# A change to a kernel

A Trainium2 kernel in Tile. Each change is traced through the code before it is run; then its result is given, and at the end why.

## The inputs

From the reference program:

~~~python
D_MODEL = 1024
BATCH = 1
SEQ = 256
DEPTH = 2
N_HEADS = 8
N_KV_HEADS = 2
HEAD_DIM = 64
Q_PER_KV = N_HEADS // N_KV_HEADS
ATTN_WIDTH = N_HEADS * HEAD_DIM
KV_WIDTH = N_KV_HEADS * HEAD_DIM
N_BRANCH = 3
CMP_LEN = 32
CMP_STRIDE = 16
CMP_HIDDEN = 128
SEL_LEN = 64
SEL_TOPK = 16
N_LOCAL_SEL = 2
WINDOW = 512
Q_BLOCK = 64
CONV_WIDTH = D_MODEL // 2
CONV_KERNEL = 31
MIX_WIDTH = ATTN_WIDTH + CONV_WIDTH
IN_WIDTH = ATTN_WIDTH + 6 * KV_WIDTH + N_HEADS * N_BRANCH + 2 * CONV_WIDTH
ROPE_THETA = 500000.0
ROPE_DIM = HEAD_DIM // 4
D_FF = 7 * D_MODEL // 2
N_EXPERTS = 8
TOP_K = 2
MOE_BLOCK = 128
EPS = 1e-6
GRID_W = 64
CTX_LEN = 256
N_MIXERS = 4
ROPE_THETA_2 = 10000.0
NEG_INF = -1e30
Q_BLOCK_2 = 128
D_FF_2 = -(-(8 * D_MODEL) // (3 * 256)) * 256
SWA_HEADS = D_MODEL // HEAD_DIM
SWA_KV_HEADS = 4
SWA_WINDOW = 128
NA_HEADS = D_MODEL // HEAD_DIM
NA_KH = 8
NA_KW = 16
NA_QCB = 16
NA_SLAB = 2 * NA_KW
POOL_WINDOWS = (2, 4, 8, 16)
POOL_GROUPS = len(POOL_WINDOWS)
def setup_inputs(seed=0):
    out = dict(first_inputs(seed))
    for name, value in second_inputs(seed + 1).items():
        if name != "x":
            out[name + "_2"] = value
    return out
def setup_inputs(seed=0):
    import zlib
    import numpy as np
    out = dict(_drawn_inputs(seed))
    spreads = {}
    factors = {'q_norm_g': 5.591,
     'k_norm_g': 4.055,
     'cmp_pos_k': 7.355,
     'conv_ln_b': 3.106,
     'b_ada_2': 6.117,
     'g_mix_2': 8.0,
     'g_ffn_2': 3.683,
     'swa_g_q_2': 8.0,
     'swa_g_k_2': 8.0,
     'swa_sink_2': 8.0,
     'na_g_q_2': 8.0,
     'na_g_k_2': 8.0,
     'na_rpb_2': 8.0}
    for name, (base, spread) in spreads.items():
        noise = np.random.default_rng([zlib.crc32(name.encode()), seed]).standard_normal(out[name].shape)
        drawn = base * np.exp(spread * noise) if base else spread * noise
        out[name] = jnp.asarray(drawn.astype(out[name].dtype))
    for name, factor in factors.items():
        out[name] = (out[name] * factor).astype(out[name].dtype)
    return out
~~~

## The kernel

This version passes the check below. Parts that the changes do not touch are left out, as marked.

~~~python
from contextlib import ExitStack
import math
import numpy as np
import concourse.bass as bass
import concourse.tile as tile
from concourse import mybir
F32 = mybir.dt.float32
F32R = mybir.dt.float32r
BF16 = mybir.dt.bfloat16
I32 = mybir.dt.int32
AF = mybir.ActivationFunctionType
OP = mybir.AluOpType
AX = mybir.AxisListType
PSUM = bass.MemoryType.PSUM
D = 1024
S = 256
HD = 64
# ... lines 18 to 21 left out
NE = 8
CONST_COLS = {}
def _const_array():
    parts = []
    pos = 0
# ... lines 27 to 52 left out
    rp = np.zeros((128, 2, 2, 2, 16), np.float32)
    for t in range(2):
        tok = t * 128 + p
# ... lines 56 to 72 left out
class Net:
# ... lines 74 to 78 left out
        self.ctx = ctx
        self.loaded = []
        self.more = None
        P = lambda name, **kw: ctx.enter_context(tc.tile_pool(name=name, **kw))
# ... lines 83 to 90 left out
    def mm(self, name="mm", dt=F32):
        return self.ps.tile([128, 512], dt, tag="mm", bufs=4, name=name)
    def load(self, src, pool=None, bufs=0):
# ... lines 94 to 97 left out
        raw = (pool or self.wp).tile([128, 4, 512], F32, tag="raw", bufs=bufs or self.nraw, name="raw")
# ... lines 99 to 101 left out
    def slab(self, src, nk, n, name="w"):
        nc = self.nc
        res = []
        for k0 in range(0, nk, 4):
            kk = min(4, nk - k0)
            raw = self.loaded.pop(0) if self.loaded else self.load(src[k0 * 128:(k0 + kk) * 128, :])
            for i in range(0, kk, 2):
                hi = self.wp.tile([128, 2, 512], F32R, tag="whi", bufs=self.nhi, name=name + "_hi")
# ... lines 110 to 115 left out
    def slab256(self, src, name="w"):
        nc = self.nc
        raw = self.wp.tile([128, 4, 512], F32, tag="raw", bufs=self.nraw, name=name + "_raw")
# ... lines 119 to 121 left out
        for i in range(2):
            hl = [self.wp.tile([128, 2, 512], F32R, tag=tag, bufs=self.nhi, name=name + tag) for tag in ("whi", "wlo")]
# ... lines 124 to 128 left out
        mm = self.nc.tensor.matmul
        mm(out, lh, rh, start=start, stop=False, **kw)
        mm(out, ll, rh, start=False, stop=False, **kw)
        mm(out, lh, rl, start=False, stop=stop, **kw)
    def split(self, hi, lo, src):
        self.nc.scalar.activation(hi, src, AF.Copy)
        self.nc.vector.tensor_tensor(lo, src, hi.bitcast(F32), op=OP.subtract)
# ... lines 136 to 170 left out
        self.col = {}
# ... lines 172 to 196 left out
        pt = self.mm()
# ... lines 198 to 215 left out
        nc.vector.tensor_tensor(rw, rw, bc(self.col[("ffn_norm_g", 1)][:, :, None], [128, 8, NE]), op=OP.mult)
# ... lines 217 to 221 left out
    def rope_tables(self, z):
# ... lines 223 to 225 left out
        pos = a["positions"]
        nc.sync.dma_start(pi[:, 0:2], pos.rearrange("o (t p) -> p (o t)", p=128))
        for h in range(2):
            nc.sync.dma_start(pi[15 * h:15 * h + 15, 2:3],
                                bass.AP(tensor=pos.tensor, offset=pos.offset + 31, ap=[[16, 15], [1, 1]]))
# ... lines 231 to 242 left out
        for i, shift in ((0, 0.25), (1, 0.0)):
# ... lines 244 to 246 left out
            nc.vector.tensor_scalar(n, n, magic, None, op0=OP.subtract)
# ... lines 248 to 255 left out
    def rstd_of(self, ss, shape, n, eng, name="rstd"):
# ... lines 257 to 259 left out
        self.rsqrt(r, v, *(self.small.tile(shape, F32, tag=f"rs{i}{shape[-1]}", name="rst") for i in "tu"), eng)
# ... lines 261 to 278 left out
            e.tensor_scalar(t, t, -0.5, 1.5, op0=OP.mult, op1=OP.add)
            e.tensor_tensor(r, t, r, op=OP.mult)
    def row_rstd(self, x, pool):
        nc = self.nc
        sq = pool.tile([128, D], F32, tag="s4", bufs=3, name="sqj")
# ... lines 284 to 295 stand in the diff
                    r = self.rstd_of(ss, [128, 1], D, nc.vector)
                    nc.vector.tensor_scalar(xs[t], h[:, t], r, None, op0=OP.mult)
                for k in range(0, 8, 2):
                    pt = self.mm("xt")
                    for i in range(2):
                        for t in range(2):
                            o = 256 * i + 128 * t
                            nc.tensor.transpose(pt[:, o:o + 128], xs[t][:, (k + i) * 128:(k + i + 1) * 128], self.ident)
                    dst = [z[:, k:k + 2, t0 * 128:t0 * 128 + 256] for z in (xh, xl)]
                    p2 = pt.rearrange("p (i t) -> p i t", i=2)
                    if b is None:
                        for i in range(2):
                            nc.scalar.activation(dst[0][:, i], p2[:, i], AF.Copy, scale=a[:, k + i:k + i + 1])
# ... lines 309 to 315 stand in the diff
                                                 bias=b[:, k + i:k + i + 1])
                        else:
                            nc.vector.tensor_scalar(v[:, i], p2[:, i], a[:, k + i:k + i + 1], b[:, k + i:k + i + 1],
                                                    op0=OP.mult, op1=OP.add)
                    self.split(dst[0], dst[1], v)
    def mcol(self, i, who, part):
        o = 48 * who + 8 * part
        return self.mcols[:, i, o:o + 8]
    def to_T(self, hi, lo, src, t, T=None):
        nc = self.nc
        for h in range(2):
# ... lines 327 to 331 left out
            self.split(hi[:, 4 * h:4 * h + 4, t * 128:(t + 1) * 128], lo[:, 4 * h:4 * h + 4, t * 128:(t + 1) * 128], v)
    def brow(self, pool, src, n, tag, bufs=1, eng=None):
        t = pool.tile([128, n], F32, tag=tag, bufs=bufs, name=tag)
        (eng or self.nc.gpsimd).dma_start(t, bass.AP(tensor=src.tensor, offset=src.offset, ap=[[0, 128], [1, n]]))
        return t
    def head_rms(self, pool, v, gains, tag="hsq", bufs=1, eng="PP"):
        nc = self.nc
        H = v.shape[1]
        sq = pool.tile([128, H, HD], F32, tag=tag, bufs=bufs, name="hsq")
        nc.scalar.activation(sq, v, AF.Square)
        ss = self.small.tile([128, H], F32, tag=f"hss{H}", name="hss")
        nc.vector.tensor_reduce(ss, sq, axis=AX.X, op=OP.add)
# ... lines 344 to 348 left out
    def sigmoid_(self, out, x):
        nc = self.nc
        nc.scalar.activation(out, x, AF.Tanh, scale=0.5)
        nc.vector.tensor_scalar(out, out, 0.5, 0.5, op0=OP.mult, op1=OP.add)
    def mixer1(self, l):
        nc, a, tc = self.nc, self.a, self.tc
        P = 128
        x = self.x
        with ExitStack() as es:
            pool = es.enter_context(tc.tile_pool(name=f"mix{l}", bufs=1))
            if l == 0:
                g_row = self.brow(pool, a["attn_norm_g"][l], D, "s4", 3, nc.sync)
            xh = pool.tile([P, 8, S], F32R, tag="xh", name="xh")
            xl = pool.tile([P, 8, S], F32R, tag="xl", name="xl")
            w_in = a["w_in"][l]
            if l:
                self.norm_T(xh, xl, [(x, 0, self.col[("attn_norm_g", 1)], None)], pool, "s4", 3)
            for t in range(2 - 2 * l):
                r = self.row_rstd(x[:, t], pool)
                xs = pool.tile([P, D], F32, tag="s4", bufs=3, name="xs")
                nc.vector.scalar_tensor_tensor(xs, x[:, t], r, g_row, op0=OP.mult, op1=OP.mult)
                self.to_T(xh, xl, xs, t)
# ... lines 371 to 375 left out
            w0 = self.slab(w_in[:, 512:1024], 8, 512, "wkv")
# ... lines 377 to 384 left out
            w0 = self.slab(w_in[:, 1024:1304], 8, 280, "wkw")
# ... lines 386 to 389 left out
            w0 = self.slab(w_in[:, 0:512], 8, 512, "wq")
# ... lines 391 to 400 left out
            for t in range(2):
                self.head_rms(pool, pr[:, t], [(0, 8, qg), (8, 10, kg[:, 64:128]), (10, 12, kg[:, 128:192])], "s4", 3)
                self.rope16(pool, pr[:, t], self.rope1[:, 0, t], self.rope1[:, 1, t], P)
                hl = pool.tile([P, 8, 2, HD], F32R, tag="s4", bufs=3, name="hl")
# ... lines 405 to 452 left out
        P = 128
# ... lines 454 to 482 left out
        mm = self.nc.tensor.matmul
        mm(out, wh, xh, start=start, stop=False, **kw)
        mm(out, wh, xl, start=False, stop=False, **kw)
        mm(out, wl, xh, start=False, stop=stop, **kw)
# ... lines 487 to 489 left out
    def rope16(self, pool, v, cos, sin, np_):
        nc = self.nc
        H = v.shape[1]
# ... lines 493 to 505 left out
        P = 128
# ... lines 507 to 533 left out
        P = 128
        pt = self.mm("pt")[:, :384]
# ... lines 536 to 543 left out
    def compress(self, l, pool, cv, kg):
        nc, a = self.nc, self.a
        P = 128
        R = pool.tile([P, 2, 16, 32], F32, name="cmpr")
        for t in range(2):
# ... lines 549 to 552 left out
            for i in range(2):
                dst = R[0:HD, i, :, :30].rearrange("p l (h n) -> p l h n", h=2)
                m = 8 if t == 0 else 7
                nc.vector.tensor_copy(dst[:, :, :, 8 * t:8 * t + m], src[:, i, :, :, :m])
                dst = R[HD:P, i, :, :30].rearrange("p l (h n) -> p l h n", h=2)
# ... lines 558 to 583 left out
        pos = self.small.tile([P, 2], F32, tag="cpos", name="cpos")
# ... lines 585 to 591 left out
        nc.scalar.activation(t1, t1, AF.Tanh, scale=math.sqrt(2.0 / math.pi))
# ... lines 593 to 603 left out
        pt = self.mm("kct", F32R)
# ... lines 605 to 621 left out
    def head_rms30(self, pool, kc, g):
        nc = self.nc
        sq = pool.tile([128, HD], F32, name="sq30")
# ... lines 625 to 630 left out
        P = 128
# ... lines 632 to 639 left out
        pt = self.mm("cv")
# ... lines 641 to 645 left out
    def conv(self, l, pool, xh, xl, parts):
        nc = self.nc
        P = 128
# ... lines 649 to 674 left out
        sq = pool.tile([P, 4, S], F32, tag="s4", bufs=3, name="csq")
# ... lines 676 to 679 left out
        rs = pool.tile([P, 4, S], F32, tag="s4", bufs=3, name="crs")
        nc.vector.tensor_scalar(rs[:, 1], pv[:, :S], EPS, None, op0=OP.add)
        self.rsqrt(rs[:, 0], rs[:, 1], rs[:, 2], rs[:, 3], nc.vector)
        rs = rs[:, 0]
# ... lines 684 to 687 left out
        nc.scalar.activation(sq, y, AF.Tanh, scale=0.5)
        nc.vector.tensor_scalar(sq, sq, 0.5, 0.5, op0=OP.mult, op1=OP.add)
        nc.vector.tensor_tensor(y, y, sq, op=OP.mult)
        mh, ml = (pool.tile([P, 4, S], F32R, tag=tag, name="mc" + tag) for tag in ("xh", "xl"))
        self.split(mh, ml, y)
        parts.append((mh, ml))
    def ffn_in(self, xh, xl, wg, wu, T, hh, hl, pool):
        nc = self.nc
        P = 128
        nj = wg[0][0].shape[-1] // P
        si = []
        for w in (wg, wu):
            per = 512 // T
            bk = [b[:, i * T:(i + 1) * T] for b in [self.mm("gu") for _ in range(0, nj, per)] for i in range(per)]
            for k in range(8):
                for j in range(nj):
                    js = slice(j * P, (j + 1) * P)
                    self.mm3w(bk[j], w[k][0][:, js], w[k][1][:, js], xh[:, k, :T], xl[:, k, :T], k == 0 and j % per == 0,
                              k == 7, skip_group_check=True)
            for j in range(nj):
# ... lines 708 to 710 left out
                else:
                    nc.vector.tensor_tensor(si[j], si[j], bk[j], op=OP.mult)
                    self.split(hh[:, j, :T], hl[:, j, :T], si[j])
    def ffn1(self):
        nc, a, tc = self.nc, self.a, self.tc
        P = 128
        x = self.x
        with tc.tile_pool(name="ffn1", bufs=1) as pool:
            xh = pool.tile([P, 8, S], F32R, name="xh")
            xl = pool.tile([P, 8, S], F32R, name="xl")
            self.norm_T(xh, xl, [(x, 0, self.col[("ffn_norm_g", 0)], None)], pool, "s4", 3)
# ... lines 722 to 724 left out
            def down(s, hh, hl):
                for n in range(2):
                    w = self.slab(wd[s * 512:(s + 1) * 512, n * 512:(n + 1) * 512], 4, 512, "wd")
                    yield 0
                    for t in range(2):
                        for k in range(4):
                            self.mm3(acc[t][n], hh[:, k, t * P:(t + 1) * P], hl[:, k, t * P:(t + 1) * P], w[k][0],
                                     w[k][1], s == 0 and k == 0, s == ns - 1 and k == 3)
            prev = None
            for s in range(ns):
                hh = pool.tile([P, 4, S], F32R, tag="hh", bufs=2, name="hh")
                hl = pool.tile([P, 4, S], F32R, tag="hl", bufs=2, name="hl")
                c = slice(s * 512, (s + 1) * 512)
                sg = self.slab(wg[:, c], 8, 512, "wg")
                yield 1
                su = self.slab(wu[:, c], 8, 512, "wu")
                yield 1
                self.ffn_in(xh, xl, sg, su, S, hh, hl, pool)
                if prev:
                    yield from down(*prev)
                prev = (s, hh, hl)
            yield from down(*prev)
            for t in range(2):
# ... lines 748 to 754 stand in the diff
        wg, wu, wd = a["moe_w_gate"][0], a["moe_w_up"][0], a["moe_w_down"][0]
        with tc.tile_pool(name="moe", bufs=1) as pool:
            raws = [(w[0], h, c) for c in (0, 512) for w in (wg, wu) for h in (0, 512)]
            raws += [(wd[0], 0, 0), (wd[0], 0, 512), (wg[0], 0, 1024), (wg[0], 512, 1024)]
            def ahead(n):
                for _ in range(n):
                    w, h, c = raws.pop(0)
                    loaded.append(self.load(w[h:h + 512, c:c + 512]))
# ... lines 763 to 770 stand in the diff
            with tc.tile_pool(name="route", bufs=1) as rp:
                xh = rp.tile([P, 8, S], F32R, name="xh")
                xl = rp.tile([P, 8, S], F32R, name="xl")
                for h in range(2):
                    for t in range(2):
                        pt = self.mm("xt")
                        for k in range(4):
                            nc.tensor.transpose(pt[:, k * P:(k + 1) * P], x[:, t, (4 * h + k) * P:(4 * h + k + 1) * P], self.ident)
                        o = slice(t * P, (t + 1) * P)
                        self.split(xh[:, 4 * h:4 * h + 4, o], xl[:, 4 * h:4 * h + 4, o], pt.rearrange("p (k t) -> p k t", k=4))
# ... lines 781 to 804 stand in the diff
        P = 128
        x = self.x
        wg, wu, wd = a["moe_w_gate"][0], a["moe_w_up"][0], a["moe_w_down"][0]
        ns = DFF // 512
        most = nc.values_load(cnt[0:1, 0:1], min_val=0, max_val=S)
        with tc.If(most > P):
            with tc.tile_pool(name="over", bufs=1) as pool:
                no = pool.tile([P, 1], F32, name="no")
                nc.vector.memset(no, -1.0)
                with tc.For_i(0, NE, 1) as e:
                    nc.vector.tensor_scalar(no, no, 1.0, None, op0=OP.add)
                    pick = pool.tile([P, NE], F32, name="pick")
                    nc.vector.tensor_scalar(pick, self.c["iota"][:, :NE], no, None, op0=OP.is_equal)
                    pe = pool.tile([P, 2, 2], F32, name="pe")
                    tmp = pool.tile([P, 2, NE], F32, name="ptmp")
                    for i, z in enumerate((pos, gate)):
                        nc.vector.tensor_tensor(tmp, z, bc(pick[:, None, :], [P, 2, NE]), op=OP.mult)
                        nc.vector.tensor_reduce(pe[:, i], tmp, axis=AX.X, op=OP.add)
                    nc.vector.tensor_scalar(pe[:, 0], pe[:, 0], -128.0, None, op0=OP.add)
                    oh = pool.tile([P, 2, P], F32R, name="ooh")
                    ohT = pool.tile([P, 2, P], F32R, name="oohT")
                    for t in range(2):
                        nc.vector.tensor_scalar(oh[:, t], self.c["iota"], pe[:, 0, t:t + 1], None, op0=OP.is_equal)
                    pt = self.mm("oht", F32R)
                    for t in range(2):
                        nc.tensor.transpose(pt[:, t * P:(t + 1) * P], oh[:, t], self.identr)
# ... lines 831 to 853 stand in the diff
                        for w_, first in ((wg, True), (wu, False)):
                            pt = self.mm("gu")
                            for k0 in range(0, 8, 4):
                                for k, w in enumerate(weights(dyn(w_, slice(k0 * P, (k0 + 4) * P), c)), k0):
                                    self.mm3(pt, eh[:, k], el[:, k], *w, k == 0, k == 7)
                            if first:
# ... lines 860 to 863 left out
                        hl = pool.tile([P, 4, P], F32R, tag="ohl", name="ohl")
# ... lines 865 to 867 left out
                        self.split(hh, hl, pt.rearrange("p (j t) -> p j t", j=4))
                        for n in range(2):
                            for k, w in enumerate(weights(dyn(wd, c, slice(n * 512, (n + 1) * 512)))):
                                self.mm3(y[n], hh[:, k], hl[:, k], *w, s == 0 and k == 0,
                                         s == ns - 1 and k == 3)
                    yh, yl = (pool.tile([P, 4, P], F32R, tag=y, name=y).rearrange("p j t -> p (j t)") for y in ("ohh", "ohl"))
                    for n in range(2):
                        o = slice(n * 512, (n + 1) * 512)
                        self.split(yh, yl, y[n])
                        for t in range(2):
                            pt = self.mm("cmb")
                            nc.tensor.matmul(pt, ohT[:, t], yh, start=True, stop=False)
                            nc.tensor.matmul(pt, ohT[:, t], yl, start=False, stop=True)
                            nc.vector.scalar_tensor_tensor(x[:, t, o], pt, pe[:, 1, t:t + 1], x[:, t, o], op0=OP.mult,
                                                           op1=OP.add)
    def route(self, rp, xh, xl, rs, gate, pos, cnt):
        nc, a = self.nc, self.a
        P = 128
        pl = self.mm("lgT")
        for k in range(8):
            for i, z in enumerate((xh, xl)):
                nc.tensor.matmul(pl[:2 * NE, :S], self.router[:, k], z[:, k], start=k + i == 0, stop=k + i == 8)
        lT = rp.tile([2 * NE, S], F32, name="lT")
        nc.vector.tensor_copy(lT, pl[:2 * NE, :S])
        pt = self.mm("lg")
        for t in range(2):
            nc.tensor.matmul(pt[:, t * NE:(t + 1) * NE], lT[:, t * P:(t + 1) * P], self.fold, start=True, stop=True)
        lg = rp.tile([P, 2, NE], F32, name="lg")
        nc.vector.tensor_copy(lg, pt[:, :2 * NE].rearrange("p (t e) -> p t e", t=2))
        gr = rp.tile([P, 2, NE, NE], F32, name="gr")
        eq = rp.tile([P, 2, NE, NE], F32, name="eq")
        sh = [P, 2, NE, NE]
# ... lines 900 to 903 left out
        nc.vector.tensor_tensor(m64(eq), m64(eq), bc(self.c["before"][:, None, :], [P, 2, 64]), op=OP.mult)
        nc.vector.tensor_tensor(gr, gr, eq, op=OP.add)
        rk = rp.tile([P, 2, NE], F32, name="rk")
        nc.vector.tensor_reduce(rk, gr, axis=AX.X, op=OP.add)
        sel = rp.tile([P, 2, NE], F32, name="sel")
        nc.vector.tensor_scalar(sel, rk, 1.5, None, op0=OP.is_lt)
        selb = rp.tile([P, 2, NE], BF16, name="selb")
        nc.vector.tensor_copy(selb, sel)
        pp = self.mm("pos")
# ... lines 913 to 917 left out
        nc.vector.scalar_tensor_tensor(pos, pp[:, :16].rearrange("p (t e) -> p t e", t=2), 1.0, sel, op0=OP.add,
                                       op1=OP.mult)
        nc.vector.tensor_scalar(pos, pos, -1.0, None, op0=OP.add)
        cf = rp.tile([P, 1], F32, name="cf")
        nc.vector.tensor_reduce(cf, pp[:, 16:24], axis=AX.X, op=OP.max)
        nc.vector.tensor_copy(cnt, cf)
        mx = rp.tile([P, 2], F32, name="lmx")
        nc.vector.tensor_reduce(mx, lg, axis=AX.X, op=OP.max)
        nc.vector.tensor_tensor(gate, lg, bc(mx[:, :, None], [P, 2, NE]), op=OP.subtract)
        for t in range(2):
            nc.scalar.activation(gate[:, t], gate[:, t], AF.Exp, scale=rs[t])
        nc.vector.tensor_tensor(gate, gate, sel, op=OP.mult)
        nc.vector.tensor_reduce(mx, gate, axis=AX.X, op=OP.add)
        nc.vector.reciprocal(mx, mx)
        nc.vector.tensor_tensor(gate, gate, bc(mx[:, :, None], [P, 2, NE]), op=OP.mult)
    def gather(self, pool, th, tl, pos, e):
        nc = self.nc
        P = 128
        oh = pool.tile([P, 2, 2, P], F32R, tag="oh", bufs=2, name="oh")
        for i in range(2):
            for t in range(2):
# ... lines 939 to 954 stand in the diff
        wg, wu, wd = a["moe_w_gate"][0], a["moe_w_up"][0], a["moe_w_down"][0]
        ns = DFF // 512
        ya, ohTs = {}, {}
        def turned(oh):
            ohT = pool.tile([P, 2, 2, P], F32R, tag="ohT", bufs=2, name="ohT")
            pt = self.mm("oht", F32R)
            for i in range(2):
                for t in range(2):
                    nc.tensor.transpose(pt[:, (2 * i + t) * P:(2 * i + t + 1) * P], oh[:, t, i, :], self.identr)
            nc.scalar.copy(ohT, pt.bitcast(F32).rearrange("p (e t s) -> p e t s", e=2, t=2))
            return ohT
        def proj(w, e):
            pt = self.mm("gu")
            eh, el = xe[e]
            for k in range(8):
                self.mm3(pt, eh[:, k, :], el[:, k, :], w[k][0], w[k][1], k == 0, k == 7)
            return pt
        def turn(s, h):
            hh = pool.tile([P, 4, P], F32R, tag="hh", bufs=2, name="hh")
            hl = pool.tile([P, 4, P], F32R, tag="hl", bufs=2, name="hl")
# ... lines 975 to 977 left out
            self.split(hh, hl, pt.rearrange("p (j t) -> p j t", j=4))
            return hh, hl
        def down(e, s, hT):
            if s == 0:
                ya[e] = [self.acc("y0"), self.acc("y1")]
            hh, hl = hT
            for n in range(2):
                w = self.slab(wd[e][s * 512:(s + 1) * 512, n * 512:(n + 1) * 512], 4, 512, "wd")
                for k in range(4):
                    self.mm3(ya[e][n], hh[:, k, :], hl[:, k, :], w[k][0], w[k][1], s == 0 and k == 0,
                             s == ns - 1 and k == 3)
        def combine(e):
            yh = pool.tile([P, D], F32R, tag="yh", bufs=1, name="yh")
            yl = pool.tile([P, D], F32R, tag="yl", bufs=1, name="yl")
            for n in range(2):
                o = slice(n * 512, (n + 1) * 512)
                self.split(yh[:, o], yl[:, o], ya[e][n])
            for n in range(2):
                o = slice(n * 512, (n + 1) * 512)
                for t in range(2):
                    pt = self.mm("cmb")
                    nc.tensor.matmul(pt, ohTs[e][:, e % 2, t, :], yh[:, o], start=True, stop=False)
                    nc.tensor.matmul(pt, ohTs[e][:, e % 2, t, :], yl[:, o], start=False, stop=True)
                    nc.vector.scalar_tensor_tensor(x[:, t, o], pt, gate[:, t, e:e + 1], x[:, t, o], op0=OP.mult,
                                                   op1=OP.add)
        prev = None
        for e in range(NE):
            if e % 2 == 0:
                if e:
                    oh, xe = self.gather(xpool, th, tl, pos, e)
                ohTs[e] = ohTs[e + 1] = turned(oh)
            for s in range(ns):
                c = slice(s * 512, (s + 1) * 512)
                pg = proj(w0 or self.slab(wg[e][:, c], 8, 512, "wg"), e)
# ... lines 1012 to 1017 stand in the diff
                nc.vector.tensor_tensor(h, h, pu, op=OP.mult)
                if prev:
                    down(prev[0], prev[1], hT)
                    if prev[1] == ns - 1:
# ... lines 1022 to 1026 left out
    def ada_setup(self):
# ... lines 1028 to 1031 left out
        i0 = self.col["c"]
# ... lines 1033 to 1037 left out
        self.mod = self.dram.tile([2, 2, 6 * D], F32, name="mod")
        self.mcols = const.tile([128, 2, 96], F32, name="mcols")
    def ada(self, pool, i, own=0):
# ... lines 1041 to 1043 left out
        scratch = lambda: pool.tile([128, 16, HD], F32, tag="hsq", bufs=1, name="ada").rearrange("p h d -> p (h d)")
# ... lines 1045 to 1064 left out
        yield
        start()
        for s in range(12):
            if s:
                yield
            pt = self.mm("ada")
# ... lines 1071 to 1084 left out
        pt = self.mm("mr")
# ... lines 1086 to 1099 left out
        h, l = (pool.tile(y.shape, F32R, name=f"part{i}{c}") for c in "hl")
# ... lines 1101 to 1103 left out
    def last_tok(self, weights, f, tiles):
        for n in range(2):
            o = slice(n * 512, (n + 1) * 512)
            w = weights(o)
            for ts in (tiles,) if n == 0 else [(t,) for t in tiles]:
# ... lines 1109 to 1113 left out
                for b, t in zip(bk, ts):
                    yield o, t, b
    def proj256(self, w, xs, order, dst):
        for n in order:
            b = self.acc("pj")
            xh, xl = xs[n]
            for t in range(2):
                if t or n != order[0]:
                    yield
                o = slice(t * 128, (t + 1) * 128)
                for k in range(8):
                    self.mm3(b[:, 256 * t:256 * t + 256], xh[:, k, o], xl[:, k, o], w[k][0], w[k][1], k == 0, k == 7)
            self.nc.scalar.copy(dst[:, 2 * n:2 * n + 2].rearrange("p t h d -> p (t h d)"), b)
    def rope_axial(self, pool, v):
        nc = self.nc
        sh = [128, 2, 4, 2, 16]
        rp = self.c["rope2"].rearrange("p (t i a f) -> p t i a f", t=2, i=2, a=2)
        cb, sb = bc(rp[:, :, 0, None], sh), bc(rp[:, :, 1, None], sh)
# ... lines 1132 to 1138 left out
        nc.vector.tensor_tensor(x1, x1, t2, op=OP.subtract)
        nc.vector.tensor_tensor(x2, x2, t1, op=OP.add)
    @staticmethod
    def all(gen):
        for _ in gen:
            pass
    @staticmethod
    def pipeline(units, fill, steps, lead=0):
        last, n = None, 0
        for _ in range(lead):
            next(fill, None)
        u = next(units)
        while u:
            probs, pv = u
            p = probs()
            for _ in range(steps[n % len(steps)]):
# ... lines 1155 to 1161 left out
    def heads_pv(self, pool, out, v, p, chunks, perm, first, last):
        P = 128
        for i in range(0, chunks, 2):
# ... lines 1165 to 1169 left out
                        self.nc.tensor.transpose(pt[:, (2 * k + t) * P:(2 * k + t + 1) * P], p[j](t, i + k), perm)
                z.append(pool.tile([P, 512], F32, tag="pT", bufs=self.npT, name="pT"))
                self.copy_pT(z[-1], pt)
            for k in range(2):
                self.pair(out, [v(i + k, j) for j in range(2)], [y[:, 256 * k:256 * k + 256] for y in z], first and i + k == 0,
# ... lines 1175 to 1189 stand in the diff
            nsink = pool.tile([P, 16], F32, name="nsink")
            nc.gpsimd.tensor_scalar(nsink, sink, -1.0, None, op0=OP.mult)
            wq = a["swa_w_qkv_2"][0]
            kk = pool.tile([P, 4, 4, HD], F32, name="kk")
            v = pool.tile([P, 4, 4, HD], F32, name="v")
            wk, w0 = (self.slab256(wq[:, o:o + 256], "wk") for o in (1024, 0))
            q0 = pool.tile([P, 4, 4, HD], F32, tag="qr", bufs=2, name="qr")
            self.all(self.proj256(wk, xs, (1,), kk))
            self.all(self.proj256(w0, xs, (1,), q0))
            self.all(self.proj256(wk, xs, (0,), kk))
# ... lines 1200 to 1202 left out
            pool = es2.enter_context(tc.tile_pool(name="swa_a", bufs=1))
# ... lines 1204 to 1206 left out
            def queries():
                for g in range(4):
                    if g == 0:
                        qr = q0
                        yield from self.proj256(w0, xs, (0,), qr)
                    else:
                        qr = main.tile([P, 4, 4, HD], F32, tag="qr", bufs=2, name="qr")
                        yield from self.proj256(self.slab256(wq[:, g * 256:(g + 1) * 256], "wq"), xs, (1, 0), qr)
# ... lines 1215 to 1217 left out
                    if g == 0:
                        yield
                        yield from self.proj256(self.slab256(wq[:, 1280:1536], "wv"), xs, (1, 0), v)
            def units():
                for g in range(4):
# ... lines 1223 to 1226 left out
                    for c in range(2):
                        if g + c == 0 or c and g < 3:
                            kT[g + c] = keys(g + c)
                        yield from pair(g, c, kT[g], q[g])
            def keys(g):
                kT = pool.tile([P, 2, 512], F32R, tag="kT", bufs=2, name="kT")
                kl = pool.tile([P, 4, 2, 2, HD], F32R, tag="kq", bufs=1, name="kl")
                self.split(kl[:, :, 0], kl[:, :, 1], bc(kk[:, :, g, None, :], [P, 4, 2, HD]))
                for i in range(2):
# ... lines 1236 to 1238 left out
                    nc.scalar.copy(kT[:, i], pt.bitcast(F32))
                return kT
            def pair(g, c, kT, qr):
                ql = pool.tile([P, 4, 2, 2, HD], F32R, tag="kq", bufs=1, name="ql")
                self.split(ql[:, :, :, 0], ql[:, :, :, 1], qr[:, :, 2 * c:2 * c + 2])
# ... lines 1244 to 1287 left out
        nc.vector.tensor_tensor(xs, t, xs, op=OP.add)
    def swa_probs(self, pool, hg, ctx, q, kT, sink, nsink):
        nc = self.nc
        P = 128
# ... lines 1292 to 1319 left out
    def na(self, hc):
        nc, a, tc = self.nc, self.a, self.tc
        P = 128
        x = self.x
        with ExitStack() as es:
            pool = es.enter_context(tc.tile_pool(name="na", bufs=1))
            xs = [[pool.tile([P, 8, 256], F32R, tag=z + "lc"[who], name=z) for z in ("xh", "xl")] for who in range(2)]
# ... lines 1327 to 1408 left out
        P = 128
# ... lines 1410 to 1426 left out
    def ffn2(self, i, hc):
        nc, a, tc = self.nc, self.a, self.tc
        P = 128
        T = 512 if hc is not None else 256
        nt = T // P
        x = self.x
        with ExitStack() as es:
            pool = es.enter_context(tc.tile_pool(name=f"ffn2{i}x", bufs=1))
            xh = pool.tile([P, 8, T], F32R, name="xh")
            xl = pool.tile([P, 8, T], F32R, name="xl")
# ... lines 1437 to 1440 left out
            g = [self.brow(pool, self.mod[i, who, 5 * D:6 * D], D, f"g{who}", 1, nc.sync) for who in range(nt // 2)]
            y = pool.tile([P, nt, D], F32, name="y")
            res = lambda t, o: (x, hc)[t // 2][:, t % 2, o]
            cuts = [(c, min(512, DFF2 - c)) for c in range(0, DFF2, 512)]
            last = len(cuts) - 1
            def down(s, c, n, hh, hl):
                for o in (slice(0, 512), slice(512, 1024)):
                    w = self.slab(wd[c:c + n, o], n // P, 512, "wd")
                    yield 1
                    for t, b in enumerate(self.proj_tok(w, hh, hl, range(nt), 512)):
# ... lines 1451 to 1454 left out
            todo = [(t, slice(o, o + 512)) for o in (0, 512) for t in range(nt)]
            def gated(s, n):
                for t, o in [todo.pop(0) for _ in range(n) if s == last and todo]:
                    self.gated_add(pool, res(t, o), y[:, t, o], g[t // 2][:, o])
            prev = []
            for s, (c, n) in enumerate(cuts):
                hh = pool.tile([P, 4, T], F32R, tag="hh", bufs=2, name="hh")
                hl = pool.tile([P, 4, T], F32R, tag="hl", bufs=2, name="hl")
                sg = self.slab(wgu[:, c:c + n], 8, n, "wg")
                yield 1
                gated(s, 3)
                su = self.slab(wgu[:, DFF2 + c:DFF2 + c + n], 8, n, "wu")
                yield 1
                gated(s, 3)
                self.ffn_in(xh, xl, sg, su, T, hh, hl, pool)
                yield 1
                gated(s, 2)
                prev.append((s, c, n, hh, hl))
                if 0 < s < last:
                    yield from down(*prev.pop(0))
            f = [(hh[:, k], hl[:, k]) for _, _, n, hh, hl in prev for k in range(n // P)]
# ... lines 1476 to 1482 left out
    def weave(main, filler):
        for n in main:
            for _ in range(n):
                next(filler, None)
        for _ in filler:
            pass
# ... lines 1489 to 1494 left out
    def run(self, stage=99, first=1):
        nc, a = self.nc, self.a
        self.nraw, self.nhi = 3, 5
        self.setup()
        if first > 1:
# ... lines 1500 to 1506 stand in the diff
                self.weave(self.mixer1(0), iter(()))
            elif st == 2:
# ... lines 1509 to 1527 stand in the diff
            elif st == 7:
                self.na(self.hc)
            elif st == 8:
                self.weave(self.ffn2(1, None), iter(()))
        if stage >= 8:
# ... lines 1533 to 1536 left out
def body(tc, args, out, stage=99, first=1):
    with ExitStack() as ctx:
        Net(tc, ctx, args, out).run(stage, first)
_INS = ["x", "positions", "attn_norm_g", "ffn_norm_g", "w_in", "w_out", "q_norm_g", "k_norm_g", "cmp_pos_k", "cmp_w1_k",
        "cmp_w2_k", "cmp_pos_v", "cmp_w1_v", "cmp_w2_v", "conv_w", "conv_b", "conv_ln_g", "conv_ln_b", "ffn_w_gate",
        "ffn_w_up", "ffn_w_down", "moe_router", "moe_w_gate", "moe_w_up", "moe_w_down", "c_2", "ctx_2", "c_ctx_2",
        "w_ada_2", "b_ada_2", "g_mix_2", "g_ffn_2", "w_gate_up_2", "w_down_2", "swa_w_qkv_2", "swa_g_q_2",
        "swa_g_k_2", "swa_sink_2", "swa_w_o_2", "na_w_qkv_2", "na_g_q_2", "na_g_k_2", "na_rpb_2", "na_w_o_2"]
def kernel(**inputs):
# ... lines 1546 to 1553 left out
    out = nc.dram_tensor("out_0_dram", (1, S, D), F32, kind="ExternalOutput").ap()
# ... lines 1555 to 1558 left out
~~~

## The check

Each version is built for the chip and then run in the instruction-level simulator with its race detector on. The run must end, and the outputs must be finite and agree with the reference within bounds. A version can fail by a data race, a semaphore race, a deadlock, NaN or inf, wrong values, a read of memory that it has not written, or a refusal by the build. The simulator fills memory that was never written with NaN and refuses most reads of bytes that still belong to an earlier tile. Tile gives a tile its slot at its first write; tiles of one tag take their slots in the order in which the code first writes them, while other ready work may be reordered; a deadlock over slots is found when the kernel is built. The race detector takes semaphore waits and drains, with what follows from them, as order. Queue order serves between TensorE's matmuls and transposes, except in the row-tile case below; on another engine it does not order a compute instruction's write after an earlier compute instruction's read, whatever the distance. It also counts as data races, when nothing orders them, two engines on one PSUM bank and 32-partition quadrant, reads included; two matmuls from different row tiles of one tiling mode into one bank and quadrant; and two Pool instructions in which different Q7 cores both read or both write the same 16 partitions, the cores being counted from each operand's start partition. A wait on an engine's compute instruction covers its earlier compute instructions. Most reads of SBUF or PSUM bytes last written under another tensor's name are refused, padding included.

## Change 1, to the kernel above

~~~diff
--- before.py
+++ after.py
@@ -284,12 +284,13 @@
         ss = self.small.tile([128, 1], F32, name="ss")
         nc.scalar.activation(sq, x, AF.Square, accum_out=ss)
         return self.rstd_of(ss, [128, 1], D, nc.vector)
-    def norm_T(self, xh, xl, srcs, pool=None, tag="xs", bufs=4):
+    def norm_T(self, xh, xl, srcs, pool=None, tag="xs", bufs=4, tags=None):
         nc = self.nc
         with ExitStack() as es:
             pool = pool or es.enter_context(self.tc.tile_pool(name="norm", bufs=1))
             for h, t0, a, b in srcs:
-                xs = [pool.tile([128, D], F32, tag=tag, bufs=bufs, name="xs") for _ in range(2)]
+                xs = [pool.tile([128, D], F32, tag=tags[t] if tags else tag, bufs=1 if tags else bufs, name="xs")
+                      for t in range(2)]
                 for t in range(2):
                     ss = self.small.tile([128, 1], F32, tag="ss", name="ss")
                     nc.scalar.activation(xs[t], h[:, t], AF.Square, accum_out=ss)
@@ -309,7 +310,7 @@
                             nc.vector.scalar_tensor_tensor(dst[1][:, i], p2[:, i], a[:, k + i:k + i + 1],
                                                            dst[0][:, i].bitcast(F32), op0=OP.mult, op1=OP.subtract)
                         continue
-                    v = pool.tile([128, 2, 256], F32, tag="v", bufs=2, name="v")
+                    v = pool.tile([128, 2, 256], F32, tag=tags[2] if tags else "v", bufs=2, name="v")
                     for i in range(2):
                         if k % 4 == 0:
                             nc.scalar.activation(v[:, i], p2[:, i], AF.Identity, scale=a[:, k + i:k + i + 1],
@@ -748,7 +749,7 @@
                 for n in range(2):
                     xs = x[:, t, n * 512:(n + 1) * 512]
                     nc.vector.tensor_tensor(xs, acc[t][n], xs, op=OP.add)
-    def moe(self, g_row):
+    def moe(self, tok, prep):
         nc, a, tc = self.nc, self.a, self.tc
         P = 128
         x = self.x
@@ -763,8 +764,8 @@
             loaded = []
             self.more, self.turn = pool, -1
             ahead(self.nraw + self.nextra)
-            th = pool.tile([P, 2, D], F32R, name="th")
-            tl = pool.tile([P, 2, D], F32R, name="tl")
+            th = tok.tile([P, 2, D], F32R, tag="th", bufs=1, name="th")
+            tl = tok.tile([P, 2, D], F32R, tag="tl", bufs=1, name="tl")
             gate = pool.tile([P, 2, NE], F32, name="gate")
             pos = pool.tile([P, 2, NE], F32, name="pos")
             cnt = pool.tile([P, 1], I32, name="cnt")
@@ -781,24 +782,24 @@
                 rs = []
                 for t in range(2):
                     ss = self.small.tile([P, 1], F32, tag="ss", name="ss")
-                    sq = rp.tile([P, D], F32, tag="xs", bufs=3, name="sq")
+                    sq = rp.tile([P, D], F32, tag="sq", bufs=2, name="sq")
                     nc.scalar.activation(sq, x[:, t], AF.Square, accum_out=ss)
                     rs.append(self.rstd_of(ss, [P, 1], D, nc.vector))
                 self.route(rp, xh, xl, rs, gate, pos, cnt)
                 for t in range(2):
-                    xs = rp.tile([P, D], F32, tag="xs", bufs=3, name="xs")
-                    nc.gpsimd.tensor_tensor(xs, x[:, t], g_row, op=OP.mult)
-                    nc.scalar.activation(th[:, t], xs, AF.Copy, scale=rs[t])
-                    nc.vector.scalar_tensor_tensor(tl[:, t], xs, rs[t], th[:, t].bitcast(F32), op0=OP.mult, op1=OP.subtract)
+                    nc.scalar.activation(th[:, t], x[:, t], AF.Copy, scale=rs[t])
+                    nc.vector.scalar_tensor_tensor(tl[:, t], x[:, t], rs[t], th[:, t].bitcast(F32), op0=OP.mult, op1=OP.subtract)
             oh, xe = self.gather(pool, th, tl, pos, 0)
             self.loaded = loaded
             w0 = self.slab(wg[0][:, :512], 8, 512, "wg")
             ahead(len(w0) // 4)
             self.loaded = []
+            if prep:
+                prep(None)
             self.overflow(th, tl, pos, gate, cnt)
             self.loaded = loaded
             with tc.tile_pool(name="experts", bufs=1) as ep:
-                self.experts(pool, ep, th, tl, pos, gate, oh, xe, w0)
+                self.experts(pool, ep, th, tl, pos, gate, oh, xe, w0, prep)
             self.more = None
     def overflow(self, th, tl, pos, gate, cnt):
         nc, a, tc = self.nc, self.a, self.tc
@@ -831,23 +832,21 @@
                     nc.scalar.copy(ohT.rearrange("p t s -> p (t s)"), pt[:, :256].bitcast(F32))
                     eh = pool.tile([P, 8, P], F32R, name="oeh")
                     el = pool.tile([P, 8, P], F32R, name="oel")
-                    for z, dst in ((th, eh), (tl, el)):
-                        for k0 in range(0, 8, 4):
-                            pt = self.mm("xe")
-                            for k in range(4):
-                                for t in range(2):
-                                    nc.tensor.matmul(pt[:, k * P:(k + 1) * P], z[:, t, (k0 + k) * P:(k0 + k + 1) * P],
-                                                     oh[:, t], start=t == 0, stop=t == 1)
-                            nc.scalar.copy(dst[:, k0:k0 + 4], pt.rearrange("p (k t) -> p k t", k=4))
+                    for k in range(8):
+                        pt = self.mm("xe")[:, :P]
+                        for n, (z, t) in enumerate(((th, 0), (th, 1), (tl, 0), (tl, 1))):
+                            nc.tensor.matmul(pt, z[:, t, k * P:(k + 1) * P], oh[:, t], start=n == 0, stop=n == 3)
+                        g = self.col[("ffn_norm_g", 1)][:, k:k + 1]
+                        nc.scalar.activation(eh[:, k], pt, AF.Copy, scale=g)
+                        nc.vector.scalar_tensor_tensor(el[:, k], pt, g, eh[:, k].bitcast(F32), op0=OP.mult, op1=OP.subtract)
                     y = [self.acc("oy") for _ in range(2)]
                     dyn = lambda w, r, c: w[bass.ds(e, 1), r, c].rearrange("o k n -> (o k) n")
                     def weights(src):
                         raw = self.load(src, pool, 1)
-                        for i in range(0, 4, 2):
-                            wh, wl = (pool.tile([P, 2, 512], F32R, name="ow" + y) for y in "hl")
-                            self.split(wh, wl, raw[:, i:i + 2])
-                            for k in range(2):
-                                yield wh[:, k], wl[:, k]
+                        for k in range(4):
+                            wh, wl = (pool.tile([P, 512], F32R, name="ow" + y) for y in "hl")
+                            self.split(wh, wl, raw[:, k])
+                            yield wh, wl
                     for s in range(ns):
                         c = slice(s * 512, (s + 1) * 512)
                         h = pool.tile([P, 512], F32, name="oh_")
@@ -939,16 +938,18 @@
                 nc.vector.tensor_scalar(oh[:, t, i, :], self.c["iota"], pos[:, t, e + i:e + i + 1], None, op0=OP.is_equal)
         eh = pool.tile([P, 8, 2 * P], F32R, tag="eh", bufs=1, name="eh")
         el = pool.tile([P, 8, 2 * P], F32R, tag="el", bufs=1, name="el")
-        for k in range(8):
+        for k in range(0, 8, 2):
             pt = self.mm("xe")
-            for i, z in enumerate((th, tl)):
-                for t in range(2):
-                    nc.tensor.matmul(pt[:, i * 256:(i + 1) * 256], z[:, t, k * P:(k + 1) * P],
-                                     oh[:, t], start=t == 0, stop=t == 1)
-            nc.scalar.copy(eh[:, k, :], pt[:, 0:256])
-            nc.vector.tensor_copy(el[:, k, :], pt[:, 256:512])
+            for i in range(2):
+                o = slice(i * 256, (i + 1) * 256)
+                for n, (z, t) in enumerate(((th, 0), (th, 1), (tl, 0), (tl, 1))):
+                    nc.tensor.matmul(pt[:, o], z[:, t, (k + i) * P:(k + i + 1) * P], oh[:, t], start=n == 0, stop=n == 3)
+                g = self.col[("ffn_norm_g", 1)][:, k + i:k + i + 1]
+                nc.scalar.activation(eh[:, k + i, :], pt[:, o], AF.Copy, scale=g)
+                nc.vector.scalar_tensor_tensor(el[:, k + i, :], pt[:, o], g, eh[:, k + i, :].bitcast(F32), op0=OP.mult,
+                                               op1=OP.subtract)
         return oh, {e + i: (eh[:, :, i * P:(i + 1) * P], el[:, :, i * P:(i + 1) * P]) for i in range(2)}
-    def experts(self, xpool, pool, th, tl, pos, gate, oh, xe, w0):
+    def experts(self, xpool, pool, th, tl, pos, gate, oh, xe, w0, prep):
         nc, a = self.nc, self.a
         P = 128
         x = self.x
@@ -1012,6 +1013,8 @@
                 w0 = None
                 h = pool.tile([P, 512], F32, tag="h", bufs=2, name="h")
                 nc.scalar.activation(h, pg, AF.Silu)
+                if prep and (e, s) == (NE - 1, 2):
+                    prep(pool)
                 if prev:
                     hT = turn(prev[1], prev[2])
                 pu = proj(self.slab(wu[e][:, c], 8, 512, "wu"), e)
@@ -1175,15 +1178,14 @@
                           last and i + k == chunks - 1)
     def copy_pT(self, z, pt):
         self.nc.scalar.copy(z, pt)
-    def swa(self, hc):
+    def swa(self, hc, xc):
         nc, a, tc = self.nc, self.a, self.tc
         P = 128
         x = self.x
         with ExitStack() as es:
             pool = es.enter_context(tc.tile_pool(name="swa", bufs=1))
-            xs = [[pool.tile([P, 8, 256], F32R, tag=z + "lc"[who], name=z) for z in ("xh", "xl")] for who in range(2)]
-            for who, h in ((1, hc), (0, x)):
-                self.norm_T(*xs[who], [(h, 0, self.mcol(0, who, 1), self.mcol(0, who, 0))])
+            xs = [[pool.tile([P, 8, 256], F32R, tag=z + "l", name=z) for z in ("xh", "xl")], xc]
+            self.norm_T(*xs[0], [(x, 0, self.mcol(0, 0, 1), self.mcol(0, 0, 0))])
             gq = self.brow(pool, a["swa_g_q_2"][0], HD, "gq")
             gk = self.brow(pool, a["swa_g_k_2"][0], HD, "gk")
             sink = self.brow(pool, a["swa_sink_2"][0], 16, "sink")
@@ -1500,7 +1502,7 @@
             with self.tc.tile_pool(name="setup", bufs=1) as pool:
                 self.setup2(pool.tile([128, 1152], F32, name="setup"))
         for st in range(first, 9):
-            if st > stage or st == 4 != first:
+            if st > stage or st in (4, 5) and st != first:
                 continue
             self.eng = nc.gpsimd if st in self.POOL else nc.vector
             if st == 1:
@@ -1509,19 +1511,21 @@
                 with self.tc.tile_pool(name="ada0", bufs=1) as pool:
                     self.weave(self.ffn1(), self.ada(pool, 0, 4))
             elif st == 3 or st == first == 4:
-                with self.tc.tile_pool(name="moeg", bufs=1) as pool:
-                    g_row = self.brow(pool, a["ffn_norm_g"][1], D, "moe_g", 1, nc.sync)
-                    if st == 3:
-                        self.weave(self.mixer1(1), iter(()))
-                    if stage > 3:
-                        self.moe(g_row)
-            elif st == 5:
-                if first == 5:
-                    with self.tc.tile_pool(name="ada", bufs=1) as pool:
-                        self.weave(iter(()), self.ada(pool, 0))
-                self.hc = self.ctx.enter_context(self.tc.tile_pool(name="ctxp", bufs=1)).tile([128, 2, D], F32, name="hc")
-                nc.gpsimd.dma_start(self.hc, a["ctx_2"][0].rearrange("(t p) d -> p t d", p=128))
-                self.swa(self.hc)
+                if st == 3:
+                    self.weave(self.mixer1(1), iter(()))
+                if stage > 3:
+                    self.hc = self.ctx.enter_context(self.tc.tile_pool(name="ctxp", bufs=1)).tile([128, 2, D], F32, name="hc")
+                    with self.tc.tile_pool(name="tokens", bufs=1) as tok:
+                        xc = []
+                        def prep(pool):
+                            if not pool:
+                                nc.sync.dma_start(self.hc, a["ctx_2"][0].rearrange("(t p) d -> p t d", p=128))
+                                return
+                            xc.extend(tok.tile([128, 8, 256], F32R, tag=z, bufs=1, name="ctx" + z) for z in ("th", "tl"))
+                            self.norm_T(*xc, [(self.hc, 0, self.mcol(0, 1, 1), self.mcol(0, 1, 0))], pool, tags=("yh", "yl", "h"))
+                        self.moe(tok, prep if stage > 4 else None)
+                        if stage > 4:
+                            self.swa(self.hc, xc)
             elif st == 6:
                 with self.tc.tile_pool(name="ada1", bufs=1) as pool:
                     self.weave(self.ffn2(0, self.hc), iter(()))
~~~

### Trace

1. Hunks in order.
- `norm_T` gains `tags`: the two `xs` tiles take `tags[0]`, `tags[1]` with `bufs=1`, and `v` takes `tags[2]` with `bufs=2`.
- `moe(tok, prep)`: `th`, `tl` move to pool `tok` (tags "th", "tl", bufs 1). `sq` gets its own tag with 2 bufs. The gain row is dropped, so tokens are `x * rs`. `prep(None)` is called before `overflow`, and `prep` goes to `experts`.
- `overflow`: one 4-matmul group per k in a `mm` bank, with the gain column applied at the copy. Weights are split per k into [P,512] tiles.
- `gather`: two 256-column groups per bank, each with 4 matmuls, gain at the copy.
- `experts`: `prep(pool)` is called at (7, 2), between the Silu and `turn`.
- `swa(hc, xc)`: the context operand comes from `xc`.
- `run`: stage 5 merges into stage 3. `hc` is allocated early, and `xc` takes tags "th"/"tl" in `tok`.

2. Gain move. Is the result still x·rstd·g? Before, `xs = x * g_row` was scaled by `rs`. Now th+tl = x·rs, the one-hot matmul selects token columns, and the output's partition is feature k·128+p. The column `self.col[("ffn_norm_g", 1)][:, k + i:k + i + 1]` is indexed by partition and k, and the router line already multiplies `rw` by the same [128, 8] column. Hi is the rounded `activation`, lo is `pt*g - eh`. The values agree.

3. Gather bank groups. For k=0, i=0 writes columns 0:256 with n=0 start and n=3 stop; then i=1 does the same for 256:512. The PSUM page says a start clears the bank's written bits but not its data. Group i=0 is complete by then and only read afterwards, so nothing is lost. Scalar and Vector both read `pt[:, o]`, but Vector also reads `eh`, which Scalar writes from that bank, so it is ordered behind Scalar. The next group's matmuls share the bank with those readers; Tile tracks banks for that pair.

4. Overflow. `pt` is 128 columns of one bank, a single group over th0, th1, tl0, tl1. `el` is formed from `pt`, `g` and `eh`: one PSUM tensor input, an SBUF pointer and an SBUF tensor, all legal. The `owh`/`owl` tiles shrink from [P,2,512] to [P,512], and each generated pair is consumed before the next is written. No cycle arises there, since the three matmuls of a pair need nothing later.

5. `hc` and `mcol`. `mcol(0, 1, 1)` comes from `ada(pool, 0, 4)` woven into stage 2, ahead of stage 3. These bytes have a writer.

6. `xc` slots. ctx th is [128,8,256], 8 KiB per partition, equal to th's [P,2,D]. Does th still have readers at (7, 2)? Gathers run at e = 0, 2, 4, 6 and overflow runs before the experts, so every reader precedes in code. Releasing th needs nothing that follows. `xc` is then read in `swa` under its own tile, while `tok` is still open.

7. `xs` slots "yh", "yl". Each is [128,1024] fp32, 4 KiB, like `yh` [P,D]. Previous holders are the tiles of `combine(6)`, which follows the last `down` of expert 6, triggered at (7, 0). At (7, 2) that is behind. `combine(7)` comes later and waits only on the transposes of `xs`. No cycle here.

8. Tag "h", bufs 2, in the experts pool. `v` is [128,2,256] = 512 floats, the same size as `h`. Which `h` tiles are live when `prep(pool)` runs? The order in the loop is: `h = pool.tile(... tag="h", bufs=2)`, Silu writes h, `prep(pool)`, then `hT = turn(prev[1], prev[2])`, then `pu`, then `tensor_tensor(h, h, pu)`.
- (7,0): h0 in slot A.
- (7,1): h1 in slot B; `turn(0, h0)` reads h0, freeing A.
- (7,2): h2 takes A through the Silu. h1 in B is still to be read by `turn(1, h1)`, which stands after `prep`. h2 is read by the multiply and by the turn at (7,3).

Thus v0 needs a slot while both are held. Slot A cannot come free, because h2 needs later work. Slot B frees only after the transposes of `turn(1, h1)`.

9. Could `turn` be scheduled ahead of v0, since other ready work may be reordered? Its transposes write a PSUM tile. The lines allocating it (975-977) are left out; only `pt.rearrange("p (j t) -> p j t", j=4)` is printed. Elsewhere such one-bank scratch comes from `self.mm`, tag "mm", bufs=4, while `self.acc` holds accumulators such as `y0`, `y1`. Taking it as `mm`, count the mm tiles in order at (7,2):
- pg: freed by the Silu.
- xt0, xt1, xt2, xt3, from `for k in range(0, 8, 2): pt = self.mm("xt")`.
- turn's pt.

The four xt tiles are filled by transposes of `xs`, which need no `v`. They occupy all four slots. A tag's first writes keep code order, so turn's pt is the fifth and needs an xt freed. xt0 is read only by the writes of v0, because b is given and the `b is None` branch is skipped. xt1 is read by v1, and so on; the later v's come after v0 in tag "h".

10. The ring: v0's first write waits for slot B; slot B waits for h1's transposes; these wait for an mm slot; that slot waits for xt0; xt0 waits for v0. Can another mm tile break it? Those before pg are ordinary predecessors that finish and yield at most the four slots already counted. Tiles after turn's, such as pu, are behind it. Two v's in flight would not help, as even the first has no slot. The ring does not depend on timing, so it closes on every schedule.

11. Remaining places. In `swa`, `xs` becomes [own, xc], and index 1 is the context as `proj256` expects with order (1,0). xh and xl of `xc` are both written by `norm_T`. The `sq` tag change leaves two independent slots. The `ctxp` pool is entered before `tokens`, so pool nesting stays in order.

12. Weighing. The arithmetic and the PSUM groups close. What remains is the slot ring of tags "h" and "mm" at (7, 2), met while the kernel is scheduled, before any value is computed. The only uncertainty is the unprinted allocation in `turn`; on a separate PSUM tag the ring would open. The forecast is a deadlock over slots found at build.

Verdict before the run: it deadlocks (chance of passing: 12 in 100).

### Result

The version deadlocked.

~~~text
DeadlockException: Deadlock detected!
Tile v_15567 (needed by I-15568, InstActivation from kernel.py::316) is waiting for a slot of tag 'h' of pool 'experts' (bufs=2); all of that tag's slots are held by h_15376, h_15524.
Tile ht_15604 (needed by I-15605, InstMatmult from kernel.py::978) is waiting for a slot of tag 'mm' of pool 'psum' (bufs=4); all of that tag's slots are held by xt_15562, xt_15572, xt_15582, xt_15592.
Tile wd_hi_15663 (needed by I-15665, InstActivation from kernel.py::111) is waiting for a slot of tag 'whi' of pool 'weights' (bufs=5); all of that tag's slots are held by wd_hi_15659, wu_hi_15613, wu_hi_15617, wu_hi_15623, wu_hi_15627.
Tile raw_15857 (needed by I-15858, InstDMACopy from kernel.py::100) is waiting for a slot of tag 'raw' (without tag= or offset=, a tile's tag is its name) of pool 'weights' (bufs=3); all of that tag's slots are held by raw_15657, raw_15825, raw_15847.
Tile raw_15903 (needed by I-15904, InstDMACopy from kernel.py::100) is waiting for a slot of tag 'raw' (without tag= or offset=, a tile's tag is its name) of pool 'moe' (bufs=6); all of that tag's slots are held by raw_15679, raw_15701, raw_15711, raw_15757, raw_15767, raw_15803.
If the tiles on a line above must be live at the same time, raise bufs= for their tag or give some of them another tag.
  line 1559, in kernel: with tile.TileContext(nc) as tc:
~~~

## Trying a fix

Steps 8 to 10 found it: `v_15567` lacks an "h" slot behind `h_15376` and `h_15524`; `ht_15604`, the turn's tile, lacks an "mm" slot behind four `xt` tiles. The turn must precede `prep(pool)`, so its transposes release one "h" slot.

~~~diff
--- before.py
+++ after.py
@@ -1014,8 +1014,8 @@
                 h = pool.tile([P, 512], F32, tag="h", bufs=2, name="h")
                 nc.scalar.activation(h, pg, AF.Silu)
+                if prev:
+                    hT = turn(prev[1], prev[2])
                 if prep and (e, s) == (NE - 1, 2):
                     prep(pool)
-                if prev:
-                    hT = turn(prev[1], prev[2])
                 pu = proj(self.slab(wu[e][:, c], 8, 512, "wu"), e)
                 nc.vector.tensor_tensor(h, h, pu, op=OP.mult)
~~~

The turn's "mm" tile now precedes all `xt` tiles, so the transposes of the older `h` run and free its slot. The newer `h` keeps the other until its multiply. The four `v` tiles then pass singly through the free slot, each releasing an `xt` for `pu`. No space is added. The remaining risk is a fault in the operand handover to `swa`, or in left-out lines, that the deadlock hid. Chance of passing: 80 in 100.

The patched version passed the check.

The run confirms the order chosen and, as a whole, the hunks behind the deadlock, none tested alone; the patched version was not run on a chip. The fault is cured, and `prep(pool)` still stands before `pu`; its tiles now queue behind the turn's. "The turn must precede" is too strong: by the same count a third "h" buffer would also open the ring, if SBUF has room for it; that was not run. "until its multiply" is false: the turn at (7, 3) reads that `h` last.

## Why change 1 failed

The check states the deciding rule: a slot is given at first write, and tiles of one tag are first written in code order. That a tile keeps its slot until its last access is how Tile releases tiles, and the holders in the message fit it. Before the change, the context `norm_T` ran in `swa` without a `pool` argument, so its `v` had tag "v" in a pool of its own, apart from any `h`.

On a chip. The build stops while the instructions are being ordered, so no program exists and nothing reaches a chip.

The trace in hindsight. Steps 8 to 10 decided it, and the message confirms each holder. Step 9 took the tile of `turn` as tag `mm` although its allocation was left out; the message settles that. Step 7 placed `combine(6)` at (7, 0) from a trigger whose following lines are left out, and step 5 took the writers of `mcols` from lines left out. The patched version, which keeps every borrowed tag and the early `hc`, passed in the simulator, so neither is a fault there.

To carry over. When a helper is inserted between a tile's write and its pending reader and borrows that tile's tag, count the live holders of the tag, then count the slots of every other shared tag, here a PSUM one, that the helper fills before the pending reader gets its own.
